# A change to a kernel

A Trainium2 kernel in Tile. Each change is traced through the code before it is run; then its result is given, and at the end why.

## The inputs

From the reference program:

~~~python
D_MODEL = 1024
BATCH = 1
SEQ = 256
DEPTH = 2
GRID_W = 64
CTX_LEN = 256
Q_BLOCK = 128
ROPE_THETA = 10000.0
NORM_EPS = 1e-6
N_MOD = 6
GQA_HEADS = 8
GQA_KV_HEADS = 2
GQA_GROUP = GQA_HEADS // GQA_KV_HEADS
GQA_HEAD_DIM = 64
GQA_WIDTH = GQA_HEADS * GQA_HEAD_DIM
LRU_WIDTH = 512
LRU_BLOCKS = 8
LRU_BLOCK_W = LRU_WIDTH // LRU_BLOCKS
CONV_WIDTH = 4
CONV_PAD = (1, 2)
LRU_C = 8.0
MLA_HEADS = 8
MLA_NOPE = 64
MLA_ROPE = 32
MLA_V = 64
MLA_Q_LORA = 384
MLA_KV_LORA = 256
MLA_WIDTH = MLA_HEADS * MLA_V
N_BRANCHES = 3
IN_WIDTHS = (GQA_WIDTH, GQA_KV_HEADS * GQA_HEAD_DIM, GQA_KV_HEADS * GQA_HEAD_DIM, LRU_WIDTH, LRU_WIDTH,
             MLA_Q_LORA, MLA_KV_LORA, MLA_ROPE, N_BRANCHES * D_MODEL)
IN_WIDTH = sum(IN_WIDTHS)
N_EXPERTS = 16
N_GROUPS = 4
EXPERTS_PER_GROUP = N_EXPERTS // N_GROUPS
TOPK_GROUPS = 1
GROUP_SCORE_TOPK = 2
TOP_K = 2
EXPERT_FF = 512
ROUTED_SCALE = 1.0
kernel_name = 'hybrid_gqa_rglru_mla_moe_prefix'
~~~

The reference program's inputs, by name, type and shape:

~~~text
x: float32 [1, 256, 1024]
c: float32 [1, 1024]
ctx: float32 [1, 256, 1024]
c_ctx: float32 [1024]
w_mod: float32 [2, 1024, 6144]
b_mod: float32 [2, 6144]
norm_mix: float32 [2, 1024]
norm_ffn: float32 [2, 1024]
w_in: float32 [2, 1024, 5536]
gqa_q_norm: float32 [2, 64]
gqa_k_norm: float32 [2, 64]
conv_w: float32 [2, 4, 512]
conv_b: float32 [2, 512]
lru_w_a: float32 [2, 2, 8, 64, 64]
lru_b_a: float32 [2, 2, 512]
lru_w_i: float32 [2, 2, 8, 64, 64]
lru_b_i: float32 [2, 2, 512]
lru_lam: float32 [2, 2, 512]
mla_q_a_norm: float32 [2, 384]
mla_w_qb: float32 [2, 384, 768]
mla_kv_a_norm: float32 [2, 256]
mla_w_kvb: float32 [2, 256, 1024]
w_branch_attn: float32 [2, 512, 1024]
w_branch_lru: float32 [2, 512, 1024]
w_branch_mla: float32 [2, 512, 1024]
w_out: float32 [2, 1024, 1024]
router_w: float32 [1024, 16]
router_bias: float32 [16]
moe_w_gate: float32 [2, 16, 1024, 512]
moe_w_up: float32 [2, 16, 1024, 512]
moe_w_down: float32 [2, 16, 512, 1024]
final_norm: float32 [1024]
~~~

## The kernel

This version passes the check below. Parts that the changes do not touch are left out, as marked.

~~~python
# ... lines 1 to 3 stand in the diff
import concourse.tile as tile
from concourse import mybir
from concourse.bass import ds
F32 = mybir.dt.float32
F32R = mybir.dt.float32r
BF = mybir.dt.bfloat16
I32 = mybir.dt.int32
AF = mybir.ActivationFunctionType
OP = mybir.AluOpType
# ... lines 13 to 19 left out
NE = 16
# ... lines 21 to 24 left out
WG = 2048
SPLIT = 512
NS = 2
ND = NE - NS
DCAP = (192,) + (128,) * 4 + (64,) * 9
ROWS = (NS * 128 + sum(DCAP), NE * 64)
# ... lines 31 to 36 stand in the diff
    ("cosg", 128), ("sing", 128), ("cosm", 64), ("sinm", 64),
    ("gqk", 512), ("iota", 128), ("rbias", 16), ("tok", 4), ("rw", 256),
    ("xe", 64), ("xi", 16), ("dcap", 14), ("dbase", 14), ("adj", 16),
]
_OFF, _o = {}, 0
for _n, _w in _FIELDS:
# ... lines 43 to 48 stand in the diff
        e = ctx.enter_context
        self.const = e(tc.tile_pool(name="const", bufs=1))
        self.small = e(tc.tile_pool(name="small", bufs=4))
        self.mp = e(tc.tile_pool(name="modp", bufs=2))
        self.wp = e(tc.tile_pool(name="wp", bufs=4))
        self.sp = e(tc.tile_pool(name="split", bufs=4))
        self.ps = e(tc.tile_pool(name="ps", bufs=1, space=PSUM))
# ... lines 56 to 61 stand in the diff
    def acc(self):
        return self.ps.tile([128, 512], F32, name="acc", bufs=4)
    def at(self):
        return self.ps.tile([128, 512], F32, name="at", bufs=2)
    def tp(self):
        return self.ps.tile([128, 512], F32, name="tp", bufs=2)
    def load(self, src, k):
        n = src.shape[-1]
        w = self.wp.tile([128, WG], F32, name="w")
        self.nc.sync.dma_start(w[:, :n], src)
        return w[:, :n].rearrange("p (k n) -> p k n", k=k)
    def copy(self, out, in_):
        self.flip ^= 1
        if self.flip:
# ... lines 76 to 81 stand in the diff
        nc.tensor.matmul(acc, ah, bl, start=False, stop=False)
        nc.tensor.matmul(acc, al, bh, start=False, stop=stop)
    def rstd(self, ss, n, width):
        nc = self.nc
        v = self.small.tile([128, 8], F32, name="rv")
        r = self.small.tile([128, 8], F32, name="rr")
# ... lines 88 to 90 left out
    def split(self, src):
        nc = self.nc
        m, n = src.shape[1:]
        h = self.sp.tile([128, SPLIT], F32R, name="wh")[:, :m * n].rearrange("p (m n) -> p m n", m=m)
        l = self.sp.tile([128, SPLIT], F32R, name="wl")[:, :m * n].rearrange("p (m n) -> p m n", m=m)
        nc.scalar.copy(h, src)
        nc.vector.tensor_sub(l, src, h.bitcast(F32))
        return h, l
    def proj_pairs(self, parts, lh, ll, evac):
        n = parts[0][0].shape[2]
        kc = sum(h.shape[1] for h, _ in parts)
        for pair in ((0, 1), (2, 3)):
            accs = {t: self.acc() for t in pair}
            kk = 0
            for h, l in parts:
                for k in range(h.shape[1]):
                    for t in pair:
                        a = slice(t * 128, (t + 1) * 128)
                        self.mm3(accs[t][:, :n], lh[:, kk, a], ll[:, kk, a], h[:, k, :], l[:, k, :],
                                 kk == 0, kk == kc - 1)
                    kk += 1
            for t in pair:
                evac(t, accs[t])
# ... lines 114 to 120 stand in the diff
        step = max(1, SPLIT // n)
        kk = 0
        for w in ws:
            for k0 in range(0, w.shape[1], step):
# ... lines 125 to 131 stand in the diff
        for t in tiles:
            evac(t, accs[t])
# ... lines 134 to 140 stand in the diff
            for i in range(4):
                k = k0 + i
                nc.tensor.matmul(a[:, :n], h[:, i, :], hh[:, k, t0:], start=k == 0, stop=False)
                nc.tensor.matmul(a[:, :n], h[:, i, :], hl[:, k, t0:], start=False, stop=False)
                nc.tensor.matmul(a[:, :n], l[:, i, :], hh[:, k, t0:], start=False, stop=k == kc - 1)
        return a[:, :n]
    def setup(self):
        nc, const = self.nc, self.const
        self.cp = const.tile([128, NCONST], F32, name="cp")
        nc.scalar.dma_start(self.cp, self.I["cpack"])
# ... lines 151 to 169 left out
        with self.pool("setup") as T:
# ... lines 171 to 181 left out
            nc.scalar.activation(x, z, AF.Exp, scale=-1.0)
# ... lines 183 to 197 left out
    def mod_group(self, l, g):
        for _ in self.mod_steps(l, g):
            pass
    def mod_steps(self, l, g):
        nc = self.nc
        bias = self.mp.tile([128, 512], F32, name="mb")
        nc.scalar.dma_start(bias, self.I["bmod"][l, g])
        ps = self.acc()
        for k in range(KC):
            w = self.load(self.I["wmod"][l, g, k], 4)
            for j in range(4):
                nc.tensor.matmul(ps[32 * j:32 * j + 32, :], self.cs[:, k, :], w[:, j, :],
# ... lines 210 to 216 stand in the diff
            yield
            return
        tp = self.tp().rearrange("p (q r) -> p q r", q=4)
        for q in range(4):
            nc.tensor.transpose(tp[:, q, :], row[:, q * 128:(q + 1) * 128], self.ident)
        v = tp.rearrange("p q (j r) -> p j q r", r=32)
        A = self.const.tile([128, 2, 8], F32, name=f"modA{l}")
        B = self.const.tile([128, 2, 8], F32, name=f"modB{l}")
        gm = self.c("gmix").rearrange("p (l j q) -> p l j q", l=2, j=2)[:, l]
        for s in range(2):
            Av = A[:, s].rearrange("p (j q) -> p j q", j=2)
# ... lines 228 to 230 left out
        self.modAB[l] = (A, B)
        yield
    def mod_row(self, dst, l, g, j0, s):
        t = self.modd[l][g - 1]
        src = bass.AP(tensor=t.tensor, offset=t.offset + (32 * j0 + s) * 512, ap=[[0, 128], [32 * 512, 2], [1, 512]])
        self.nc.gpsimd.dma_start(dst.rearrange("p (j n) -> p j n", j=2), src)
# ... lines 237 to 242 left out
    def first_h(self, hp):
        nc = self.nc
        self.xT = hp.tile([128, 8, 512], F32, name="xT", bufs=1)
        for t in range(4):
# ... lines 247 to 250 left out
            for k0 in (0, 4):
# ... lines 252 to 255 left out
                self.copy(self.xT[:, k0:k0 + 4, t * 128:(t + 1) * 128], tp.rearrange("p (k q) -> p k q", q=128))
    def first_mod(self, hh, hl):
        nc = self.nc
        A, B = self.modAB[0]
        for k in range(KC):
            f = self.xT[:, k]
            for s in range(2):
                c = slice(s * 256, (s + 1) * 256)
                if s:
                    nc.scalar.activation(f[:, c], f[:, c], AF.Identity, scale=A[:, s, k:k + 1], bias=B[:, s, k:k + 1])
                else:
                    nc.vector.tensor_scalar(f[:, c], f[:, c], A[:, s, k:k + 1], B[:, s, k:k + 1],
                                            op0=OP.mult, op1=OP.add)
            nc.scalar.copy(hh[:, k, :], f)
            nc.vector.tensor_sub(hl[:, k, :], f, hh[:, k, :].bitcast(F32))
    def next_h(self, hp, x, t, l, hh, hl):
        nc = self.nc
        A, B = self.modAB[l]
# ... lines 274 to 278 left out
        for k0 in (0, 4):
# ... lines 280 to 282 left out
            for k in range(k0, k0 + 4):
                c = slice((k - k0) * 128, (k - k0 + 1) * 128)
                if k % 2:
                    nc.scalar.activation(f[:, k], tp[:, c], AF.Identity, scale=A[:, s, k:k + 1], bias=B[:, s, k:k + 1])
                else:
                    nc.vector.tensor_scalar(f[:, k], tp[:, c], A[:, s, k:k + 1], B[:, s, k:k + 1],
                                            op0=OP.mult, op1=OP.add)
        c = slice(t * 128, (t + 1) * 128)
        nc.scalar.copy(hh[:, :, c], f)
        nc.vector.tensor_sub(hl[:, :, c], f, hh[:, :, c].bitcast(F32))
    def zero_extra(self, l):
        zt = self.mp.tile([128, 512], F32, name="mb")
        self.nc.gpsimd.memset(zt, 0.0)
# ... lines 296 to 302 stand in the diff
        q0 = 256 if lat else 0
        for pr, (ha, hb) in enumerate(pairs):
            pts = {h: pool.tile([128, 4, 256], F32, name="pt", bufs=2) for h in (ha, hb)}
            for qi in range(2):
                sc = {}
                for h in (ha, hb):
# ... lines 309 to 314 stand in the diff
                    ri = self.small.tile([128, 1], F32, name="ri")
                    p = pool.tile([128, 512], F32, name="p", bufs=3)
                    nc.vector.tensor_reduce(nm, sc[h][:, :nk], axis=AX.X, op=OP.max, negate=True)
                    nc.scalar.activation(p[:, :nk], sc[h][:, :nk], AF.Exp, bias=nm, accum_out=sm)
                    nc.vector.reciprocal(ri, sm)
                    nc.vector.tensor_scalar(p[:, :nk], p[:, :nk], ri, None, op0=OP.mult)
                    tp = self.tp()
                    for c in range(nkc):
                        nc.tensor.transpose(tp[:, c * 128:(c + 1) * 128], p[:, c * 128:(c + 1) * 128], self.ident)
                    self.copy(pts[h][:, :nkc, qi * 128:(qi + 1) * 128],
                              tp[:, :nk].rearrange("p (c q) -> p c q", q=128))
            o = self.acc()
            for c in range(nkc):
                for i, h in enumerate((ha, hb)):
# ... lines 329 to 335 stand in the diff
        nc = self.nc
        self.qT = G.tile([128, 4, 512], F32, name="qT")
        self.kT = G.tile([128, 2, 512], F32, name="kT")
        self.vg = G.tile([128, 4, 128], F32, name="vg")
        gqk = self.c("gqk").rearrange("p (l f d) -> p l f d", l=2, f=4)[:, l]
        tb = G.tile([128, 2, 2, 2, 64], F32, name="tb")
        gs = G.tile([128, 64], F32, name="gs")
# ... lines 343 to 375 left out
        def put_kv(t, a):
            self.copy(self.vg[:, t, :], a[:, 128:256])
# ... lines 378 to 380 left out
            dst = slice(t * 128, (t + 1) * 128)
            for i in range(2):
                for j in range(2):
                    self.copy(self.kT[j * 64:(j + 1) * 64, i, dst], tp[i * 64:(i + 1) * 64, :128])
        def put_q(t, a):
            qn = norm_rope(a, t, 8, 0)
            tp = self.tp()
            for i in range(4):
                nc.tensor.transpose(tp[:, i * 128:(i + 1) * 128], qn[:, i * 128:(i + 1) * 128], self.ident)
# ... lines 390 to 401 stand in the diff
        for m in range(4):
            if m % 2 == 0:
                w = self.load(self.I["wx"][l, m // 2], 16)
            a = self.proj_ch(w[:, m % 2 * 8:m % 2 * 8 + 8], hh, hl, 0)
            nc.scalar.copy(zxp[:, m, :, 1:257], a.rearrange("p (s t) -> p s t", s=2))
        n = 512 - t0
        for m in range(4):
            if m % 2 == 0:
                w = self.load(self.I["wy"][l, m // 2], 16)
            a = self.proj_ch(w[:, m % 2 * 8:m % 2 * 8 + 8], hh, hl, t0)
            s = T.tile([128, 512], F32, name="sq")
            nc.scalar.activation(s[:, :n], a, AF.Square)
# ... lines 414 to 421 stand in the diff
        nc.scalar.dma_start(lw.rearrange("p a b c d -> p (a b c d)"), self.I["wlru"][l])
        cw = self.c("convw").rearrange("p (l m j) -> p l m j", l=2, m=4)
        cb = self.c("convb").rearrange("p (l m) -> p l m", l=2)
        for m in range(4):
            u = T.tile([128, 512], F32, name="u")
            u2 = u.rearrange("p (s t) -> p s t", s=2)
            nc.vector.tensor_scalar(u2, zxp[:, m, :, 0:256], cw[:, l, m, 0:1], cb[:, l, m:m + 1],
                                    op0=OP.mult, op1=OP.add)
            for j in range(1, 4):
                nc.vector.scalar_tensor_tensor(u2, zxp[:, m, :, j:j + 256], cw[:, l, m, j:j + 1], u2,
# ... lines 432 to 436 left out
            for d in range(2):
                ix = (l * 2 + d) * 4 + m
                for gi, (dst, hb) in enumerate(((tr, self.hba), (ti, self.hbi))):
                    g = self.at()
                    for i in range(2):
                        s = slice(i * 64, (i + 1) * 64)
                        nc.tensor.matmul(g[s, :], lw[s, d, gi, m, :], u[s, :], start=True, stop=True)
                    nc.scalar.activation(dst[:, d, :], g, AF.Tanh, scale=0.5, bias=hb[:, ix:ix + 1])
# ... lines 445 to 450 stand in the diff
            nc.scalar.activation(b, b, AF.Sqrt)
# ... lines 452 to 457 stand in the diff
                y = x[:, d, s]
                return y[:, ::-1] if d else y
            for d in range(2):
# ... lines 461 to 471 stand in the diff
        cos = self.c("cosm").rearrange("p (t d) -> p t d", t=2)[:, t - 2]
        sin = self.c("sinm").rearrange("p (t a b d) -> p t a b d", t=2, a=2, b=2)[:, t - 2]
        v1 = t1[:, :nh].rearrange("p h (a b d) -> p h a b d", a=2, b=2)
        v0 = z.rearrange("p h (a b d) -> p h a b d", a=2, b=2)
        for a in range(2):
            for b in range(2):
# ... lines 478 to 481 left out
    def mla_in(self, l, M, T, hh, hl, tiles):
# ... lines 483 to 490 left out
        def norm(a, n, dst):
# ... lines 492 to 495 left out
            nc.vector.tensor_scalar(dst, a, r[:, 0:1], None, op0=OP.mult)
        def put_ck(t, a):
            nc.scalar.copy(self.kr[:, t, :], a[:, 256:288])
# ... lines 499 to 503 left out
        def flip(src, n, tl, g, dh, dl):
            t0 = tl[0] * 128
            for j in range(n):
                tp = self.tp()
                for t in tl:
                    nc.tensor.transpose(tp[:, t * 128:(t + 1) * 128], src[:, t, j * 128:(j + 1) * 128], self.ident)
                f = T.tile([128, 512], F32, name="mf")
                nc.vector.tensor_scalar(f[:, t0:], tp[:, t0:], g[:, j:j + 1], None, op0=OP.mult)
                nc.scalar.copy(dh[:, j, t0:], f[:, t0:])
# ... lines 513 to 522 stand in the diff
        kms, qms = {}, {}
        def put_k(t, a):
            km = T.tile([128, 4, 96], F32, name="km", bufs=4)
            a3 = a.rearrange("p (h d) -> p h d", d=128)
            self.copy(km[:, :, 0:64], a3[:, :, 0:64])
            nc.gpsimd.tensor_copy(km[:, :, 64:96], self.kr[:, t:t + 1, :].to_broadcast([128, 4, 32]))
            self.copy(vm[:, t], a3[:, :, 64:128])
            kms[t] = km
        def put_q(t, a):
            qm = T.tile([128, 4, 96], F32, name="km", bufs=4)
            nc.scalar.activation(qm.rearrange("p h d -> p (h d)"), a[:, :384], AF.Copy, scale=MLA_SCALE)
            if t >= 2:
                self.rope_m(T, qm[:, :, 64:96], t, 4)
            qms[t] = qm
        def flip(src, dst, tl):
            t0 = min(tl) * 128
            for h in range(4):
                tp = self.tp()
                for t in tl:
# ... lines 542 to 574 stand in the diff
        ws = [[self.load(self.I["wout"][l, n, i], 4) for i in range(2)] for n in range(2)]
        rt = self.routing_tiles(XP, nt)
        nf = self.I["nffn"]
        rw = self.c("rw").rearrange("p (k e) -> p k e", e=32)
        with self.pool("am", side="right") as T:
            G = {}
            def rows(s):
# ... lines 582 to 589 left out
                G[s] = (g1, A2, B2)
            ssq = {}
            def proj(s, n):
                cols = slice(n * 512, (n + 1) * 512)
                def put(t, a):
                    y = T.tile([128, 512], F32, name="ytmp")
                    nc.vector.scalar_tensor_tensor(y, a, 0.5, G[s][0][:, cols], op0=OP.mult, op1=OP.mult)
                    nc.vector.tensor_add(x[t][:, cols], x[t][:, cols], y)
# ... lines 598 to 604 stand in the diff
                lg = T.tile([128, 2, NE], F32, name="lg")
                for i in range(2):
                    t = 2 * s + i
                    ss = self.small.tile([128, 1], F32, name="ss")
                    nc.vector.tensor_add(ss, ssq[t][:, 0:1], ssq[t][:, 1:2])
                    r = self.rstd(ss, 1, D)
                    for n in range(2):
                        cols = slice(n * 512, (n + 1) * 512)
# ... lines 613 to 619 left out
                        nc.scalar.copy(h2T[:, n * 4:n * 4 + 4, i * 128:(i + 1) * 128],
                                       tp.rearrange("p (k q) -> p k q", q=128))
                    nc.gpsimd.dma_start(self.h2d[l][(t - tiles[0]) * 128:(t - tiles[0] + 1) * 128], h2[t])
# ... lines 623 to 634 left out
                self.choose(T, rt, lg, 2 * s - tiles[0])
# ... lines 636 to 665 left out
    def choose(self, T, rt, lg, i0):
        nc = self.nc
        V = nc.vector
        t2 = slice(i0, i0 + 2)
        def tl(name, *shape):
            return T.tile([128, 2] + list(shape), F32, name="c" + name)
        sc = tl("sc", NE)
        sel = tl("sel", NE)
        nc.scalar.activation(sc, lg, AF.Tanh, scale=0.5)
# ... lines 675 to 688 left out
        def first_max(src, n, dst):
# ... lines 690 to 696 left out
            V.tensor_tensor(dst, cd[:, :, :n], mx[:, :, None].to_broadcast([128, 2, n]), op=OP.is_equal)
# ... lines 698 to 702 left out
        o1, o2 = rt["oh1"][:, t2], rt["oh2"][:, t2]
        first_max(sel, NE, o1)
        V.scalar_tensor_tensor(sel, o1, -10.0 * BIG, sel, op0=OP.mult, op1=OP.add)
        first_max(sel, NE, o2)
        V.tensor_add(rt["asg"][:, t2], o1, o2)
        pr, w1, w2, tot = tl("pr", NE), tl("w1", 1), tl("w2", 1), tl("tot", 1)
        V.tensor_mul(pr, o1, sc)
        V.tensor_reduce(w1, pr, axis=AX.X, op=OP.add)
        V.tensor_mul(pr, o2, sc)
        V.tensor_reduce(w2, pr, axis=AX.X, op=OP.add)
# ... lines 713 to 716 left out
    def ranks(self, l, T, rt, i0):
        nc = self.nc
        V = nc.vector
        ps = self.at()
# ... lines 721 to 725 left out
        t2 = slice(i0, i0 + 2)
# ... lines 727 to 730 left out
        pr = T.tile([128, 2, NE], F32, name="spr2")
        V.scalar_tensor_tensor(st, rt["rk"][:, t2], float(NE), self.c("iota")[:, None, :NE].to_broadcast([128, 2, NE]),
                               op0=OP.mult, op1=OP.add)
        for oh, n in (("oh1", "pt1"), ("oh2", "pt2")):
            fl = T.tile([128, 2], F32, name="sfl2")
            V.tensor_mul(pr, st, rt[oh][:, t2])
            V.tensor_reduce(fl, pr, axis=AX.X, op=OP.add)
            V.tensor_copy(rt[n][:, t2], fl)
        for i in (i0, i0 + 1):
            for n in ("pt1", "pt2"):
# ... lines 741 to 744 left out
                rt["sc"].append(q)
    def slots(self, l, T, rt, nt):
# ... lines 747 to 760 left out
        else:
# ... lines 762 to 778 left out
            for dst, src in ((cap, "dcap"), (base, "dbase")):
                V.tensor_mul(cm, pm, self.c(src)[:, None, :].to_broadcast(full))
                V.tensor_reduce(dst[:, NS:], cm, axis=AX.X, op=OP.add)
# ... lines 782 to 791 left out
        on = T.tile([128, nb], F32, name="xon")
# ... lines 793 to 799 left out
        V.tensor_tensor_scan(po1, on, fl1, 0.0, op0=OP.mult, op1=OP.add)
# ... lines 801 to 808 left out
        pr = T.tile([128, nt, NE], F32, name="spr")
# ... lines 810 to 813 left out
        for j in range(XJ):
            V.scalar_tensor_tensor(pr, ra, 128.0 * j, dl[:, j][:, None, :].to_broadcast(full), op0=OP.is_ge, op1=OP.mult)
            V.tensor_add(sy, sy, pr)
        for oh, dst in (("oh1", "py1"), ("oh2", "py2")):
            V.tensor_mul(pr, sy, rt[oh])
            V.tensor_reduce(fl, pr, axis=AX.X, op=OP.add)
            V.tensor_copy(rt[dst], fl)
# ... lines 821 to 848 left out
    def pick(self, T, h2, cols, put):
        nc = self.nc
        nt = len(h2)
        oh = T.tile([128, len(h2), 128], F32, name="oh", bufs=1)
        iota = self.c("iota")
        for t in range(nt):
            for c, s in cols:
                nc.vector.tensor_scalar(oh[:, t, s], iota[:, :s.stop - s.start], c[:, t], None, op0=OP.is_equal)
        for k0 in (0, 4):
            tp = self.tp()
            for k in range(4):
                for t in range(nt):
                    nc.tensor.matmul(tp[:, k * 128:(k + 1) * 128], h2[t][:, (k0 + k) * 128:(k0 + k + 1) * 128],
                                     oh[:, t], start=t == 0, stop=t == nt - 1)
            put(k0, tp.rearrange("p (k q) -> p k q", q=128))
    def full_x(self, T):
# ... lines 865 to 867 left out
        def put(k0, t3):
            nc.scalar.copy(xh[:, k0:k0 + 4], t3)
            nc.vector.tensor_sub(xl[:, k0:k0 + 4], t3, xh[:, k0:k0 + 4].bitcast(F32))
        return xh, xl, put
    def full_gather(self, l, T, T2, idx):
        nc = self.nc
        xg = self.gather(l, T2, idx, 128)
        xh, xl, put = self.full_x(T)
        for k0 in (0, 4):
# ... lines 877 to 879 left out
            put(k0, tp.rearrange("p (k q) -> p k q", q=128))
        return xh, xl
    def full_in(self, T, x, ws):
# ... lines 883 to 885 left out
        for a, w2 in ((ga, ws[0]), (ua, ws[1])):
# ... lines 887 to 893 left out
    def full_out(self, T, Y, act, wd, dst):
# ... lines 895 to 901 left out
        nc.scalar.copy(ah, t3)
# ... lines 903 to 909 left out
        nc.scalar.copy(yo[:, 0:512], ya[0])
        nc.vector.tensor_copy(yo[:, 512:], ya[1])
        nc.gpsimd.dma_start(dst, yo)
# ... lines 913 to 921 left out
    def half_in(self, T, xT, ws):
        nc = self.nc
        a = self.acc()
        for k in range(8):
            for i in range(2):
                nc.tensor.matmul(a[i * 64:i * 64 + 64], xT[:, k], ws[i][k // 4][:, k % 4], start=k == 0, stop=k == 7,
# ... lines 928 to 932 left out
    def half_out(self, T, Y, act, wd, dst):
# ... lines 934 to 945 left out
        nc.scalar.copy(yo, a)
        for i in range(2):
            nc.gpsimd.dma_start(dst[:, i * 512:(i + 1) * 512], yo[i * 64:i * 64 + 64])
    def moe(self, l, rt, h2, hs):
        nc = self.nc
        I = self.I
# ... lines 952 to 957 left out
        else:
            plan = [(("e", e), 128, e * 128) for e in range(NS)]
            row = NS * 128
            by = []
            for p in range(ND):
                by.append((("p", p), DCAP[p], row))
                row += DCAP[p]
# ... lines 965 to 969 left out
        with ExitStack() as st:
# ... lines 971 to 974 left out
            if l == 0:
                for i in range(NS):
                    xh, xl, put = self.full_x(T)
                    self.pick(T, h2, [(rt["rm"][:, :, i:i + 1], slice(0, 128))], put)
                    xs0.append((xh, xl))
                hs.close()
            T2 = e(self.pool("moe2", 2))
            todo = []
            for (kind, i), n, row in plan:
                if kind == "e":
                    ws = [[self.wload(I[m][l, i, h], 2 if m == "moed" else 4) for h in range(2)] for m in names]
                    idx = None
                else:
                    ex = nc.values_load(rt["perm"][0:1, i:i + 1], engines=eng, min_val=0, max_val=NE - 1)
                    ws = [[self.wload(I[m][l][ds(ex, 1), h].rearrange("a p n -> p (a n)"), 2 if m == "moed" else 4)
# ... lines 990 to 992 left out
                if n >= 128:
                    xs = xs0[i] if idx is None else self.full_gather(l, T, T2, idx[0])
                    act = self.full_in(T, xs, ws)
                    new.append((self.full_out, T, act, ws[2], yd[row:row + 128]))
                if n % 128:
                    if idx is not None:
                        xs = self.half_gather(l, T2, idx[n // 128][:64])
                    else:
                        if i % 2 == 0:
                            xT = T2.tile([128, 8, 128], F32, name="xT")
                            self.pick(T, h2, [(rt["rm"][:, :, i + j:i + j + 1], slice(64 * j, 64 * j + 64))
# ... lines 1004 to 1006 left out
                    act = self.half_in(T, xs, ws)
                    new.append((self.half_out, T2, act, ws[2], yd[row + n - 64:row + n]))
                for f, P, act, wd, dst in todo:
                    f(P, T, act, wd, dst)
                todo = new
            for f, P, act, wd, dst in todo:
                f(P, T, act, wd, dst)
# ... lines 1014 to 1016 left out
            with self.tc.For_i(0, n, 1) as i:
# ... lines 1018 to 1022 left out
                ws = [[self.wload(I[m][l][ds(e, 1), h].rearrange("a p n -> p (a n)"), 2 if m == "moed" else 4)
                       for h in range(2)] for m in names]
                act = self.full_in(T, self.full_gather(l, T, T2, ix[:, 0:1]), ws)
                self.full_out(T, T, act, ws[2], yd[ds(i * 128 + ROWS[l], 128)])
    def combine(self, l, T, x, rt, i, t, g2):
        nc = self.nc
        ys = []
        for n in ("py1", "py2"):
# ... lines 1031 to 1033 left out
            ys.append(y)
        nc.scalar.activation(ys[0], ys[0], AF.Copy, scale=rt["w1"][:, i, :])
# ... lines 1036 to 1039 left out
    def xsrc(self, l, t):
        if l == 0:
            return (self.I["ctx"] if t < 2 else self.I["x"])[(t % 2) * 128:(t % 2 + 1) * 128]
        return self.xd[t * 128:(t + 1) * 128]
    def pool(self, name, bufs=1, **kw):
        return self.tc.tile_pool(name=name, bufs=bufs, reuse_waits="tile", **kw)
    def layer(self, l, mix, hh, hl, kv, finish):
        nc = self.nc
# ... lines 1048 to 1076 stand in the diff
            self.zero_extra(l)
# ... lines 1078 to 1088 stand in the diff
            hs = ExitStack()
            HP = hs.enter_context(self.pool("h2p", side="right"))
            h2 = {t: HP.tile([128, D], F32, name=f"h2{t}") for t in tiles}
            rt = self.after_mix(l, XP, tiles, mh, ml, x, h2)
            mg.close()
            mix.close()
            self.moe(l, rt, [h2[t] for t in tiles], hs)
            hs.close()
            return finish(x, rt)
    def hpair(self):
        mix = ExitStack()
        MX = mix.enter_context(self.pool("mix"))
        return (mix,) + tuple(MX.tile([128, 8, 512], F32R, name=n) for n in ("hh", "hl"))
    def run(self):
        nc = self.nc
        self.setup()
        mix, hh, hl = self.hpair()
        with self.pool("hpool") as hp:
            self.first_h(hp)
            self.mod_group(0, 0)
            self.mods = (s for l, g in ((0, 1), (0, 2), (1, 0), (1, 1), (1, 2)) for s in self.mod_steps(l, g))
            kv = self.split_kv(0)
            self.first_mod(hh, hl)
        def between(x, rt):
            mix, hh, hl = self.hpair()
            kv = self.split_kv(1)
            with self.pool("cmb") as T:
# ... lines 1116 to 1118 left out
                for t in range(4):
# ... lines 1120 to 1122 left out
                    self.next_h(T, x[t], t, 1, hh, hl)
            return mix, hh, hl, kv
        def last(x, rt):
            with self.pool("cmb") as T:
# ... lines 1127 to 1129 left out
                f = self.I["fnorm"]
# ... lines 1131 to 1138 left out
        state = self.layer(0, mix, hh, hl, kv, between)
# ... lines 1140 to 1143 left out
def _rope(np, dim):
    quarter = dim // 4
    f32 = np.float32
    inv = (f32(10000.0) ** (-np.arange(quarter, dtype=f32) / f32(quarter))).astype(f32)
    p = np.arange(256)
    r, c = (p // 64).astype(f32)[:, None] * inv, (p % 64).astype(f32)[:, None] * inv
    cos = np.concatenate([np.cos(r), np.cos(r), np.cos(c), np.cos(c)], 1)
    sin = np.concatenate([-np.sin(r), np.sin(r), -np.sin(c), np.sin(c)], 1)
    return cos.astype(f32), sin.astype(f32)
def pack(np, i):
    f32 = np.float32
    g = {k: np.asarray(v, dtype=f32) for k, v in i.items()}
    A = np.ascontiguousarray
    out = {}
    fld = {}
    def chan(a, lead):
        n = a.shape[-1] // 128
        a = a.reshape(lead + (n, 128))
        return np.moveaxis(a, -1, 0).reshape(128, -1)
    def rows(a):
        return np.broadcast_to(np.asarray(a, f32).reshape(1, -1), (128, np.size(a)))
    fld["ident"] = np.eye(128, dtype=f32)
    fld["tri"] = np.triu(np.ones((128, 128), f32), 1)
    fld["cs"] = np.stack([g["c_ctx"].reshape(8, 128), g["c"].reshape(8, 128)], -1).transpose(1, 0, 2).reshape(128, 16)
    fld["gmix"] = chan(g["norm_mix"], (2,))
    fld["convw"] = np.moveaxis(g["conv_w"].reshape(2, 4, 4, 128), 3, 0).transpose(0, 1, 3, 2).reshape(128, 32)
# ... lines 1170 to 1172 left out
    for n, dim in (("g", 64), ("m", 32)):
        cos, sin = _rope(np, dim)
        for nm, t in (("cos", cos), ("sin", sin)):
            fld[nm + n] = t.reshape(2, 128, dim).transpose(1, 0, 2).reshape(128, 2 * dim)
    def swap(a):
        return a.reshape(2, 2, 2, 16)[:, :, ::-1].reshape(2, 64)
    q, k = g["gqa_q_norm"], g["gqa_k_norm"]
    fld["gqk"] = rows(np.stack([q, swap(q), k, swap(k)], 1))
    fld["iota"] = rows(np.arange(128))
    fld["rbias"] = rows(g["router_bias"])
    fld["tok"] = (np.arange(128)[:, None] + 128 * np.arange(4)[None]).astype(f32)
    rw = np.zeros((128, 8, 32), f32)
    rw[:, :, :16] = g["router_w"].reshape(8, 128, 16).transpose(1, 0, 2)
    fld["rw"] = rw.reshape(128, 256)
    fld["xe"] = rows(np.tile(np.arange(16), XJ))
    fld["xi"] = rows(np.arange(1, XL + 1))
    fld["dcap"] = rows(np.array(DCAP))
    fld["dbase"] = rows(NS * 128 + np.cumsum((0,) + DCAP[:-1]))
    fld["adj"] = rows(np.arange(16)[::-1])
    out["cpack"] = A(np.concatenate([fld[n].reshape(128, w) for n, w in _FIELDS], 1).astype(f32))
    out["x"], out["ctx"] = A(g["x"][0]), A(g["ctx"][0])
    out["nffn"], out["fnorm"] = A(g["norm_ffn"]), A(g["final_norm"])
    w = g["w_mod"].reshape(2, 8, 128, 3, 2048)
    out["wmod"] = A(w.transpose(0, 3, 1, 2, 4))
    b = np.zeros((2, 3, 4, 32, 512), f32)
    b[:, :, :, 0:2] = g["b_mod"].reshape(2, 3, 4, 1, 512)
    out["bmod"] = b.reshape(2, 3, 128, 512)
    cuts = np.cumsum([512, 128, 128, 512, 512, 384, 256, 32])
    zq, zk, zv, zx, zy, zcq, zck, zkr, zg = np.split(g["w_in"], cuts, axis=2)
    def kp(a, h=1):
        l, kk, n = a.shape
        a = A(a.reshape(l, h, kk // 128 // h, 128, n).transpose(0, 1, 3, 2, 4)).reshape(l, h, 128, -1)
        return a if h > 1 else a[:, 0]
    def mkp(a):
        l, kk, n = a.shape
        a = a.reshape(l, kk // 128, 128, n // 256, 2, 128)
        return A(a.transpose(0, 3, 2, 4, 1, 5)).reshape(l, n // 256, 128, -1)
# ... lines 1210 to 1219 stand in the diff
    lw = np.stack([g["lru_w_a"], g["lru_w_i"]], 2)
    lw = lw.reshape(2, 2, 2, 4, 2, 64, 64).transpose(0, 4, 5, 1, 2, 3, 6)
    out["wlru"] = A(lw).reshape(2, 128, 1024)
    for n, m, kk in (("moeg", "moe_w_gate", 4), ("moeu", "moe_w_up", 4), ("moed", "moe_w_down", 2)):
        a = g[m]
        out[n] = A(a.reshape(2, 16, 2, kk, 128, -1).transpose(0, 1, 2, 4, 3, 5)).reshape(2, 16, 2, 128, 2048)
    return out
def kernel(**inputs):
    import numpy as np
    import concourse.bacc as bacc
    from concourse.bass_utils import run_bass_kernel_spmd
    nc = bacc.Bacc("TRN2", target_bir_lowering=False, num_devices=1)
    arrays = {f"in_{n}_dram": a for n, a in pack(np, inputs).items()}
    ins = {n[3:-5]: nc.dram_tensor(n, a.shape, mybir.dt.from_np(a.dtype), kind="ExternalInput").ap()
# ... lines 1234 to 1238 left out
    return r.results[0]["out_0_dram"].reshape(1, 256, D)
~~~

## The check

Each version is built for the chip and then run in the instruction-level simulator with its race detector on. The run must end, and the outputs must be finite and agree with the reference within bounds. A version can fail by a data race, a semaphore race, a deadlock, NaN or inf, wrong values, a read of memory that it has not written, or a refusal by the build. The simulator fills memory that was never written with NaN and refuses most reads of bytes that still belong to an earlier tile. Tile gives a tile its slot at its first write; tiles of one tag take their slots in the order in which the code first writes them, while other ready work may be reordered; a deadlock over slots is found when the kernel is built.

## Change 1, to the kernel above

~~~diff
--- before.py
+++ after.py
@@ -1,3 +1,5 @@
+import collections
+import itertools
 import math
 from contextlib import ExitStack
 import concourse.bass as bass
@@ -31,6 +33,7 @@
 XB = (9, 7)
 XL = 16
 XJ = 4
+FILL = ((0.25, 1.0, 0.5), (1.0, 2.0, 0.5))
 _FIELDS = [
     ("ident", 128), ("tri", 128), ("cs", 16), ("gmix", 16), ("convw", 32), ("convb", 8),
     ("ba", 16), ("bi", 16), ("lam", 16), ("gcq", 6), ("gckv", 4),
@@ -43,6 +46,11 @@
     _OFF[_n] = (_o, _w)
     _o += _w
 NCONST = _o
+def some(gen, n):
+    for i in range(n):
+        next(gen, None)
+        if i % 2:
+            yield
 class Net:
     def __init__(self, tc, ins, out, ctx):
         self.tc, self.nc, self.I, self.out, self.ctx = tc, tc.nc, ins, out, ctx
@@ -56,6 +64,7 @@
         self.dr = e(tc.tile_pool(name="dr", bufs=1, space=DRAM))
         self.flip = 0
         self.modAB = {}
+        self.units, self.rate, self.credit = iter(()), 0, 0
     def c(self, name):
         o, w = _OFF[name]
         return self.cp[:, o:o + w]
@@ -76,6 +85,17 @@
             self.nc.scalar.copy(out, in_)
         else:
             self.nc.vector.tensor_copy(out, in_)
+    def feed(self, rate, *units):
+        self.drain()
+        self.units, self.rate, self.credit = itertools.chain(*units), rate, 0.0
+    def fill(self):
+        self.credit += self.rate
+        while self.credit >= 1:
+            self.credit -= 1
+            next(self.units, None)
+    def drain(self):
+        for _ in self.units:
+            pass
     def mm3(self, acc, ah, al, bh, bl, start, stop):
         nc = self.nc
         nc.tensor.matmul(acc, ah, bh, start=start, stop=False)
@@ -114,7 +134,7 @@
     def split_kv(self, l):
         w = self.load(self.I["wkv"][l], 8)
         return [self.split(w[:, k:k + 2]) for k in range(0, 8, 2)]
-    def proj_tok(self, ws, lh, ll, tiles, evac):
+    def proj_tok(self, ws, lh, ll, tiles, evac, first=0):
         accs = {t: self.acc() for t in tiles}
         n = ws[0].shape[2]
         kc = sum(w.shape[1] for w in ws)
@@ -125,7 +145,7 @@
                 h, l = self.split(w[:, k0:min(k0 + step, w.shape[1])])
                 for k in range(h.shape[1]):
                     for t in tiles:
-                        a = slice(t * 128, (t + 1) * 128)
+                        a = slice((t - first) * 128, (t - first + 1) * 128)
                         self.mm3(accs[t][:, :n], lh[:, kk, a], ll[:, kk, a], h[:, k, :], l[:, k, :],
                                  kk == 0, kk == kc - 1)
                     kk += 1
@@ -134,7 +154,7 @@
     def proj_ch(self, w, hh, hl, t0):
         nc = self.nc
         a = self.acc()
-        n = 512 - t0
+        n = hh.shape[2] - t0
         kc = w.shape[1]
         for k0 in range(0, kc, 4):
             h, l = self.split(w[:, k0:k0 + 4])
@@ -210,7 +230,7 @@
                                  start=k == 0, stop=k == KC - 1, tile_position=(0, 32 * j))
             if k < KC - 1:
                 yield
-        row = self.mp.tile([128, 512], F32, name="mb")
+        row = bias
         nc.vector.tensor_add(row, ps, bias)
         if g:
             nc.gpsimd.dma_start(self.modd[l][g - 1], row)
@@ -296,7 +316,7 @@
         for b in range(XB[l]):
             for n in range(2):
                 self.nc.gpsimd.dma_start(self.yd[l][ROWS[l] + b * 128:ROWS[l] + (b + 1) * 128, n * 512:(n + 1) * 512], zt)
-    def attend(self, pool, lat, pairs, qT, kT, v, dst, p0):
+    def attend(self, pool, lat, pairs, qT, kT, v, dst, p0, t0):
         nc = self.nc
         nk = 512 if lat else 256
         nkc = nk // 128
@@ -309,6 +329,7 @@
                     sc[h] = self.at()
                     nc.tensor.matmul(sc[h][:, :nk], qT(h)[:, q0 + qi * 128:q0 + (qi + 1) * 128], kT(h)[:, :nk],
                                      start=True, stop=True)
+                self.fill()
                 for h in (ha, hb):
                     nm = self.small.tile([128, 1], F32, name="nm")
                     sm = self.small.tile([128, 1], F32, name="sm")
@@ -329,7 +350,7 @@
                     nc.tensor.matmul(o[i * 64:(i + 1) * 64, :256], v(c, h), pts[h][:, c, :], start=c == 0,
                                      stop=c == nkc - 1)
             oh, ol = dst
-            oh, ol = oh[:, p0 + pr, q0:q0 + 256], ol[:, p0 + pr, q0:q0 + 256]
+            oh, ol = oh[:, p0 + pr, q0 - t0:q0 - t0 + 256], ol[:, p0 + pr, q0 - t0:q0 - t0 + 256]
             nc.scalar.copy(oh, o[:, :256])
             nc.vector.tensor_sub(ol, o[:, :256], oh.bitcast(F32))
     def gqa_in(self, l, G, T, hh, hl, tiles, kv):
@@ -390,12 +411,12 @@
             self.copy(self.qT[:, :, t * 128:(t + 1) * 128], tp.rearrange("p (i q) -> p i q", q=128))
         self.proj_pairs(kv, hh, hl, put_kv)
         self.proj_tok([self.load(self.I["wq"][l, i], 4) for i in range(2)], hh, hl, tiles, put_q)
-    def gqa_attend(self, T, lat, og):
+    def gqa_attend(self, T, lat, og, t0):
         def part(h):
             return slice((h % 2) * 64, (h % 2) * 64 + 64)
         self.attend(T, lat, [(2 * i, 2 * i + 1) for i in range(4)],
                     lambda h: self.qT[part(h), h // 2, :], lambda h: self.kT[part(h), h // 4, :],
-                    lambda c, h: self.vg[:, c, (h // 4) * 64:(h // 4) * 64 + 64], og, 0)
+                    lambda c, h: self.vg[:, c, (h // 4) * 64:(h // 4) * 64 + 64], og, 0, t0)
     def lru_in(self, l, zxp, gl, T, hh, hl, t0):
         nc = self.nc
         nc.vector.memset(zxp, 0.0)
@@ -414,8 +435,8 @@
             nc.vector.tensor_scalar(s[:, :n], s[:, :n], 0.044715, 1.0, op0=OP.mult, op1=OP.add)
             nc.vector.tensor_mul(s[:, :n], s[:, :n], a)
             nc.scalar.activation(s[:, :n], s[:, :n], AF.Tanh, scale=GELU_C)
-            nc.vector.scalar_tensor_tensor(gl[:, m, t0:], s[:, :n], 1.0, a, op0=OP.add, op1=OP.mult)
-    def lru(self, l, zxp, gl, T, out, need_ctx):
+            nc.vector.scalar_tensor_tensor(gl[:, m], s[:, :n], 1.0, a, op0=OP.add, op1=OP.mult)
+    def lru(self, l, zxp, gl, T, out, t0):
         nc = self.nc
         oh, ol = out
         lw = T.tile([128, 2, 2, 4, 64], F32, name="lw", bufs=1)
@@ -445,6 +466,7 @@
                 hp, hn = self.hp4[:, ix:ix + 1], self.hn4[:, ix:ix + 1]
                 nc.scalar.activation(a[:, d, :], tr[:, d, :], AF.Exp, scale=hn, bias=hn)
                 nc.scalar.activation(tr[:, d, :], tr[:, d, :], AF.Tanh, scale=hp, bias=hp)
+                self.fill()
             nc.vector.tensor_mul(b, a, a)
             for d in range(2):
                 nc.vector.scalar_tensor_tensor(b[:, d], b[:, d], 1.0, tr[:, d], op0=OP.add, op1=OP.mult)
@@ -452,6 +474,7 @@
             for d in range(2):
                 nc.vector.scalar_tensor_tensor(ti[:, d], ti[:, d], 1.0, u, op0=OP.add, op1=OP.mult)
                 nc.vector.scalar_tensor_tensor(b[:, d], b[:, d], 0.5, ti[:, d], op0=OP.mult, op1=OP.mult)
+            self.fill()
             hs = T.tile([128, 2, 512], F32, name="lhs")
             cx, lt = slice(0, 256), slice(256, 512)
             def rv(x, d, s):
@@ -461,11 +484,11 @@
                 nc.vector.tensor_tensor_scan(rv(hs, d, cx), rv(a, d, cx), rv(b, d, cx), 0.0, op0=OP.mult, op1=OP.add)
                 end = hs[:, 0, 255:256] if d == 0 else hs[:, 1, 0:1]
                 nc.vector.tensor_tensor_scan(rv(hs, d, lt), rv(a, d, lt), rv(b, d, lt), end, op0=OP.mult, op1=OP.add)
-            t0 = 0 if need_ctx else 256
             nc.vector.tensor_add(hs[:, 0, t0:], hs[:, 0, t0:], hs[:, 1, t0:])
-            nc.vector.scalar_tensor_tensor(u[:, t0:], hs[:, 0, t0:], 0.5, gl[:, m, t0:], op0=OP.mult, op1=OP.mult)
-            nc.scalar.copy(oh[:, m, t0:], u[:, t0:])
-            nc.vector.tensor_sub(ol[:, m, t0:], u[:, t0:], oh[:, m, t0:].bitcast(F32))
+            nc.vector.scalar_tensor_tensor(u[:, t0:], hs[:, 0, t0:], 0.5, gl[:, m], op0=OP.mult, op1=OP.mult)
+            nc.scalar.copy(oh[:, m], u[:, t0:])
+            nc.vector.tensor_sub(ol[:, m], u[:, t0:], oh[:, m].bitcast(F32))
+            self.fill()
     def rope_m(self, T, z, t, nh):
         nc = self.nc
         t1 = T.tile([128, 4, 32], F32, name="rm")
@@ -513,10 +536,13 @@
                 nc.vector.tensor_sub(dl[:, j, t0:], f[:, t0:], dh[:, j, t0:].bitcast(F32))
         self.proj_tok([self.load(self.I["wck"][l, i], 4) for i in range(2)], hh, hl, range(4), put_ck)
         self.proj_tok([self.load(self.I["wcq"][l, i], 4) for i in range(2)], hh, hl, tiles, put_cq)
+        self.fill()
         flip(ckn, 2, list(range(4)), self.c("gckv")[:, 2 * l:2 * l + 2], self.ckh, self.ckl)
+        self.fill()
         flip(cqn, 3, list(tiles), self.c("gcq")[:, 3 * l:3 * l + 3], self.cqh, self.cql)
     def mla_half(self, l, half, T, tiles, om):
         nc = self.nc
+        t0 = tiles[0] * 128
         qmT = T.tile([96, 4, 512], F32, name="qmT", bufs=1)
         kmT = T.tile([96, 4, 512], F32, name="kmT", bufs=1)
         vm = T.tile([128, 4, 4, 64], F32, name="vm", bufs=1)
@@ -542,33 +568,47 @@
                     nc.tensor.transpose(tp[:96, t * 128:(t + 1) * 128], src[t][:, h, :], self.ident)
                 self.copy(dst[:, h, t0:], tp[:96, t0:])
         self.proj_tok([self.load(self.I["wkvb"][l, half], 2)], self.ckh, self.ckl, range(4), put_k)
+        self.fill()
         flip(kms, kmT, list(range(4)))
         self.proj_tok([self.load(self.I["wqb"][l, half], 3)], self.cqh, self.cql, tiles, put_q)
+        self.fill()
         flip(qms, qmT, list(tiles))
         for lat in ((False, True) if 0 in tiles else (True,)):
             self.attend(T, lat, [(0, 1), (2, 3)], lambda h: qmT[:, h, :], lambda h: kmT[:, h, :],
-                        lambda c, h: vm[:, c, h, :], om, half * 2)
-    def merge(self, l, T, b, hh, hl, o, t0, m, mh=None, ml=None):
+                        lambda c, h: vm[:, c, h, :], om, half * 2, t0)
+    def gates(self, l, b, hh, hl, t0, T, th):
         nc = self.nc
         n = 512 - t0
-        oh, ol = o
         for dt in range(8):
             if l == 0:
-                for _ in range(2):
-                    next(self.mods, None)
-            w = self.load(self.I["wgb"][l, b, dt], 12)
-            z = self.proj_ch(w[:, :8], hh, hl, t0)
-            th = T.tile([128, 512], F32, name="th")
-            nc.scalar.activation(th[:, :n], z, AF.Tanh, scale=0.5)
-            p = self.proj_ch(w[:, 8:], oh, ol, t0)
-            md = m[:, dt, t0:]
-            dst = th[:, :n] if b else md
-            nc.vector.scalar_tensor_tensor(dst, th[:, :n], 1.0, p, op0=OP.add, op1=OP.mult)
-            if b:
-                nc.vector.tensor_add(md, md, th[:, :n])
-            if b == 2:
-                nc.scalar.copy(mh[:, dt, t0:], md)
-                nc.vector.tensor_sub(ml[:, dt, t0:], md, mh[:, dt, t0:].bitcast(F32))
+                next(self.mods, None)
+            if dt % 2 == 0:
+                w = self.load(self.I["wg"][l, b, dt // 2], 16)
+            z = self.proj_ch(w[:, dt % 2 * 8:dt % 2 * 8 + 8], hh, hl, t0)
+            dst = th[:, dt] if th is not None else T.tile([128, n], F32, name="th")
+            nc.scalar.activation(dst, z, AF.Tanh, scale=0.5)
+            yield dst
+    def branch(self, l, b, o, T, th, m, mh=None, ml=None):
+        nc = self.nc
+        oh, ol = o
+        n = oh.shape[2]
+        for dt in range(8):
+            if dt % 4 == 0:
+                w = self.load(self.I["wb"][l, b, dt // 4], 16)
+            g = next(th)
+            p = self.proj_ch(w[:, dt % 4 * 4:dt % 4 * 4 + 4], oh, ol, 0)
+            md = m[:, dt]
+            if b == 0:
+                nc.vector.scalar_tensor_tensor(md, g, 1.0, p, op0=OP.add, op1=OP.mult)
+            else:
+                nc.vector.scalar_tensor_tensor(g, g, 1.0, p, op0=OP.add, op1=OP.mult)
+                if b == 1:
+                    nc.vector.tensor_add(md, md, g)
+                else:
+                    nc.vector.tensor_add(g, md, g)
+                    nc.scalar.copy(mh[:, dt], g)
+                    nc.vector.tensor_sub(ml[:, dt], g, mh[:, dt].bitcast(F32))
+            yield
     def after_mix(self, l, XP, tiles, mh, ml, x, h2):
         nc = self.nc
         nt = len(tiles)
@@ -598,7 +638,7 @@
                     if n == 0:
                         ssq[t] = self.small.tile([128, 2], F32, name="ssq")
                     nc.scalar.activation(h2[t][:, cols], x[t][:, cols], AF.Square, accum_out=ssq[t][:, n:n + 1])
-                self.proj_tok(ws[n], mh, ml, (2 * s, 2 * s + 1), put)
+                self.proj_tok(ws[n], mh, ml, (2 * s, 2 * s + 1), put, tiles[0])
             def post(s):
                 _, A2, B2 = G[s]
                 h2T = T.tile([128, 8, 256], F32, name="h2T")
@@ -1048,29 +1088,52 @@
         need_ctx = l == 0
         tiles = list(range(4)) if need_ctx else [2, 3]
         t0 = tiles[0] * 128
+        n = 512 - t0
         mg = ExitStack()
         MT = mg.enter_context(self.pool("mt", 2))
         MM = mg.enter_context(self.pool("mm"))
-        m = MM.tile([128, 8, 512], F32, name="m")
+        m = MM.tile([128, 8, n], F32, name="m")
+        ths = [m] + [MM.tile([128, 8, n], F32, name=f"th{b}") if l else None for b in (1, 2)]
+        gates = [self.gates(l, b, hh, hl, t0, MT, ths[b]) for b in range(3)]
+        ready = collections.deque()
+        def known(b):
+            return (ths[b][:, dt] for dt in range(8))
+        def ahead(gen, n):
+            for _ in range(n):
+                ready.append(next(gen))
+                yield
+        def turn(gen):
+            while True:
+                yield ready.popleft() if ready else next(gen)
         def pair(pool, b):
-            return tuple(pool.tile([128, 4, 512], F32R, name=f"o{p}{b}") for p in "hl")
+            return tuple(pool.tile([128, 4, n], F32R, name=f"o{p}{b}") for p in "hl")
         with self.pool("o0") as O0:
             o0 = pair(O0, 0)
             with self.pool("lruz") as Z:
                 zxp = Z.tile([128, 4, 2, 259], F32, name="zxp")
-                gl = Z.tile([128, 4, 512], F32, name="gl")
+                gl = Z.tile([128, 4, n], F32, name="gl")
                 with self.pool("gqa1") as G1, self.pool("gqa", 2) as G:
                     self.gqa_in(l, G1, G, hh, hl, tiles, kv)
                     self.lru_in(l, zxp, gl, G, hh, hl, t0)
+                    self.feed(FILL[l][0], gates[0])
                     if need_ctx:
-                        self.gqa_attend(G, False, o0)
-                    self.gqa_attend(G, True, o0)
+                        self.gqa_attend(G, False, o0, t0)
+                    self.gqa_attend(G, True, o0, t0)
                 right = ExitStack()
                 o1 = pair(right.enter_context(self.pool("o1", side="right")), 1)
+                rest = [self.units]
+                self.units = iter(())
+                more = [gates[1], gates[2]] if l else [some(self.mods, 16), ahead(gates[1], 2)]
+                self.feed(FILL[l][1], *rest, self.branch(l, 0, o0, MT, known(0), m), *more)
                 with self.pool("lru") as L:
-                    self.lru(l, zxp, gl, L, o1, need_ctx)
-            self.merge(l, MT, 0, hh, hl, o0, t0, m)
+                    self.lru(l, zxp, gl, L, o1, t0)
+            rest = [self.units]
+            self.units = iter(())
+            if l == 0:
+                self.units = rest[0]
+                self.drain()
         o2 = pair(right.enter_context(self.pool("o2", side="right")), 2)
+        self.feed(FILL[l][2], *rest, self.branch(l, 1, o1, MT, known(1) if l else turn(gates[1]), m))
         with self.pool("mla") as M:
             with self.pool("mla1", 2) as T:
                 self.mla_in(l, M, T, hh, hl, tiles)
@@ -1078,11 +1141,12 @@
             with self.pool("mla2", 2) as T:
                 for half in range(2):
                     self.mla_half(l, half, T, tiles, o2)
-        self.merge(l, MT, 1, hh, hl, o1, t0, m)
+        self.drain()
         mr = mg.enter_context(self.pool("mrg"))
-        mh = mr.tile([128, 8, 512], F32R, name="mh")
-        ml = mr.tile([128, 8, 512], F32R, name="ml")
-        self.merge(l, MT, 2, hh, hl, o2, t0, m, mh, ml)
+        mh = mr.tile([128, 8, n], F32R, name="mh")
+        ml = mr.tile([128, 8, n], F32R, name="ml")
+        self.feed(0, self.branch(l, 2, o2, MT, known(2) if l else gates[2], m, mh, ml))
+        self.drain()
         right.close()
         with self.pool("xp", side="right") as XP:
             x = {t: XP.tile([128, D], F32, name=f"x{t}") for t in tiles}
@@ -1210,10 +1274,10 @@
     out["wq"], out["wkv"] = kp(zq, 2), A(kp(np.concatenate([zk, zv], 2)))
     out["wck"], out["wcq"] = kp(np.concatenate([zck, zkr], 2), 2), kp(zcq, 2)
     out["wx"], out["wy"] = mkp(zx), mkp(zy)
-    gt = zg.reshape(2, 8, 128, 3, 8, 128).transpose(0, 3, 4, 2, 1, 5)
+    gt = zg.reshape(2, 8, 128, 3, 4, 2, 128).transpose(0, 3, 4, 2, 5, 1, 6)
+    out["wg"] = A(gt).reshape(2, 3, 4, 128, 2048)
     br = np.stack([g["w_branch_attn"], g["w_branch_lru"], g["w_branch_mla"]], 1)
-    br = br.reshape(2, 3, 4, 128, 8, 128).transpose(0, 1, 4, 3, 2, 5)
-    out["wgb"] = A(np.concatenate([gt, br], 4)).reshape(2, 3, 8, 128, 1536)
+    out["wb"] = A(br.reshape(2, 3, 4, 128, 2, 4, 128).transpose(0, 1, 4, 3, 5, 2, 6)).reshape(2, 3, 2, 128, 2048)
     out["wout"] = A(g["w_out"].reshape(2, 2, 4, 128, 2, 512).transpose(0, 4, 1, 3, 2, 5)).reshape(2, 2, 2, 128, 2048)
     out["wkvb"] = A(g["mla_w_kvb"].reshape(2, 2, 128, 2, 512).transpose(0, 3, 2, 1, 4)).reshape(2, 2, 128, 1024)
     out["wqb"] = A(g["mla_w_qb"].reshape(2, 3, 128, 2, 384).transpose(0, 3, 2, 1, 4)).reshape(2, 2, 128, 1152)
~~~

### Trace

1. Hunks in order.
- Imports, `FILL`, `some`, `self.units/rate/credit`, `feed`, `fill`, `drain`: a queue of generators advanced from inside other code.
- `proj_tok(..., first=0)`: columns of `lh/ll` are shifted by `first`. `proj_ch`: `n = hh.shape[2] - t0`.
- `mod_steps`: `row = bias`, tag `mb` in pool `modp`, bufs 2.
- `attend`, `gqa_attend`, `mla_half`: `t0` is subtracted from the destination columns; fills are added.
- `lru_in`, `lru`: `gl`, `oh`, `ol` are n wide; fills are added. `mla_in`: two fills.
- `merge` becomes `gates` (acc, tag `th`) and `branch` (acc, `m`, `mh`, `ml`).
- `after_mix`: `first=tiles[0]`.
- `layer`: widths n, `ths`, feeds, `ahead`, `turn`, drains.
- `pack`: `wgb` is split into `wg` and `wb`.

2. Host packing. Does `wg` match its reader? The transpose (0,3,4,2,5,1,6) gives [l, b, dt pair, partition, dt%2, k, column], 2·8·128 = 2048 per row. The reader loads with k=16 and takes `dt % 2 * 8` onward, eight chunks of 128. `wb` is reshaped [l,b,k,p,half,dt,col] and transposed to [l,b,half,p,dt,k,col], 4·4·128 = 2048. The reader takes `dt % 4 * 4`, four chunks. Both fit `WG = 2048`, so this closes.

3. Narrow widths. Layer 1 has t0 = 256 and n = 256. In `attend`, q0 = 256 writes columns 0:256 of `oh`. In `lru`, `u[:, 256:]` and `gl[:, m]` are both 256 wide. `branch` calls `proj_ch(..., oh, ol, 0)`, where n = 256. `after_mix` tiles 2 and 3 read `(t-2)*128`, inside 256. Layer 0 has t0 = 0 and n = 512, and its context and latent passes write 0:256 and 256:512. This closes.

4. `row = bias`. `nc.vector.tensor_add(row, ps, bias)` has output and second input at identical addresses, with one PSUM tensor input. The skill page on PSUM allows one such input. The output is elementwise in place, and the later DMA or transposes read `row` afterwards. This closes.

5. Gate buffers. `ths[0]` is `m`; for b = 0 the tanh is written to `m[:, dt]` and `branch` overwrites it in place. Is every `m[:, dt]` written before branch 0 reads it? `feed(FILL[l][1], *rest, self.branch(l, 0, ...))` puts the remainder of gates[0] ahead of branch 0. Yes. In layer 0, `ahead(gates[1], 2)` makes two `th` tiles in `MT`, which has 2 bufs. `turn` pops both before new ones are made, and the third `th` is made after branch step 0 has finished with the first. No slot cycle there.

6. Which state can stay open across a yield? `gates` and `branch` each call `proj_ch`, which opens and finishes its acc inside one step. `mod_steps` differs: `ps = self.acc()` is taken at k = 0, matmuls follow at k = 0..7 with a yield between, and `tensor_add(row, ps, bias)` comes after k = 7. A group takes 8 `next` calls (seven yields for k < 7, then the final one), and its acc slot is held from call 1 until call 8. The acc tag has 4 slots.

7. Count of `next(self.mods)` in layer 0. The old merge made 2·8 = 16 per branch, so it ended on a group boundary before MLA. Now:
- gates[0] makes 8: group (0,1) closes at call 8. In the GQA attention there are 2 passes · 4 pairs · 2 qi = 16 fills at 0.25, hence 4 units; the other 4 move to `rest`.
- The second feed holds 4 gate units, 8 branch units, `some(self.mods, 16)` with 8 units, and `ahead` with 2 units: 22. The LRU makes 4 fills for each m, 16 in all, at rate 1.0, hence 16 units. The remaining 6 are run by `self.units = rest[0]` and `self.drain()`.
- `some` makes calls 9 to 24: groups (0,2) and (1,0) close exactly at call 24.
- `ahead(gates[1], 2)` runs `gates` for dt = 0 and 1, each with `if l == 0: next(self.mods, None)`. These are calls 25 and 26.
Call 25 opens group (1,1): bias load, new acc, k = 0. Call 26 runs k = 1. After the drain this acc has six k steps outstanding.

8. Did the earlier places tolerate an open `ps`? In `attend`, `o = self.acc()` needs one acc beside it, and `proj_ch` one more: at most three of four. `lru` takes `at` tiles. Those places close.

9. MLA entry. `self.feed(FILL[l][2], ...)` drains an empty queue and sets the credit to 0. `mla_in` then reaches `self.proj_tok([self.load(self.I["wck"][l, i], 4) ...], hh, hl, range(4), put_ck)`, with no fill before it. It takes four accs. With kk outermost and t inner, all four stay live until kk = 7, and evacuation follows. Slots: `ps` holds 1, t = 0, 1, 2 take the other 3, and t = 3 must wait for `ps`.

10. Could the scheduler run the outstanding mod matmuls early to free `ps`? They need their own `w` tile, tag `w`, 4 slots, first written in code order. Here n = 288, so `step = max(1, 512 // 288)` = 1 and each k has its own `wh/wl` pair, 4 slots each. The k = 0 pair cannot be released because t = 3 has not read it. At most k = 0..3 are split, so the first wck tile may be freed, but the second wck tile stays held. The two wcq tiles come next and cannot be split, since the `wh` order puts wck k = 4..7 before them. That is three `w` slots held.

11. The next trips: the fill after wcq brings credit to 0.5, the fill after the first flip to 1.0, and branch step 0 loads `wb`. That takes the fourth `w` slot, and its split is also behind the blocked ones. Branch steps 0 and 1 pop `ready` and advance no mods; branch step 2 is the first to reach gates[1] dt = 2 and call 27. Its k = 2 weight load comes later still in `w` order, so it has no slot.

12. The cycle: t = 3's first matmul waits for the `ps` slot; `ps` waits for its k = 2..7 matmuls; these wait for a `w` slot; the `w` slots wait for splits; the splits wait for `wh/wl` of k = 0; those wait for t = 3's matmul. Unprinted opening lines of `mla_in` are unchanged, and the printed queue starts its credit at 0, so nothing shown closes group (1,1) first.

13. Layer 1. `self.mods` is not advanced there (`if l == 0`), and gate and branch units hold no acc across yields. A held `wb` or `wg` plus two wck tiles fits 4 slots. No fault there. The narrower tiles more than offset two extra 8 KiB `th` tiles, so space is not in question.

14. Weighing: packing, widths, gate hand-over and in-place adds close. The slot cycle over `acc` at the first four-tile `proj_tok` of layer 0's MLA does not depend on timing and survives reordering. The forecast is a deadlock found when the kernel is built.

Verdict before the run: it deadlocks (chance of passing: 5 in 100).

### Result

The version deadlocked.

~~~text
DeadlockException: Deadlock detected!
Tile wh_2638 (needed by I-2640, InstTensorCopy from kernel.py::116) is waiting for a slot of tag 'wh' (without tag= or offset=, a tile's tag is its name) of pool 'split' (bufs=4); all of that tag's slots are held by wh_2574, wh_2590, wh_2606, wh_2622.
Tile mb_11065 (needed by I-11066, InstMemset from kernel.py::315) is waiting for a slot of tag 'mb' (without tag= or offset=, a tile's tag is its name) of pool 'modp' (bufs=2); all of that tag's slots are held by mb_2460, mb_4338.
Tile acc_2573 (needed by I-2587, InstMatmult from kernel.py::101) is waiting for a slot of tag 'acc' (without tag= or offset=, a tile's tag is its name) of pool 'ps' (bufs=4); all of that tag's slots are held by acc_2462, acc_2570, acc_2571, acc_2572.
Tile w_3013 (needed by I-3014, InstDMACopy from kernel.py::80) is waiting for a slot of tag 'w' (without tag= or offset=, a tile's tag is its name) of pool 'wp' (bufs=4); all of that tag's slots are held by w_2568, w_2752, w_2754, w_2938.
If the tiles on a line above must be live at the same time, raise bufs= for their tag or give some of them another tag.
  line 1300, in kernel: with tile.TileContext(nc) as tc:
~~~

## Trying a fix

Step 12's cycle: `acc_2462` is the open group's `ps`, `acc_2573` tile t = 3, `wh_2574` to `wh_2622` k = 0..3, and `w_2568` the second wck half. `mb_2460` is that group's bias. Calls 25 to 32 must finish before MLA, so `some` takes them from gates[1].

~~~diff
--- before.py
+++ after.py
@@ -581,5 +581,5 @@
         n = 512 - t0
         for dt in range(8):
-            if l == 0:
+            if l == 0 and b != 1:
                 next(self.mods, None)
             if dt % 2 == 0:
@@ -1124,5 +1124,5 @@
                 rest = [self.units]
                 self.units = iter(())
-                more = [gates[1], gates[2]] if l else [some(self.mods, 16), ahead(gates[1], 2)]
+                more = [gates[1], gates[2]] if l else [some(self.mods, 24), ahead(gates[1], 2)]
                 self.feed(FILL[l][1], *rest, self.branch(l, 0, o0, MT, known(0), m), *more)
                 with self.pool("lru") as L:
~~~

The 40 calls become 8 in gates[0], 24 in `some` and 8 in gates[2]. Call 32 closes group (1,1) before MLA; group (1,2) opens only after it, so both four-tile projections have all four accs. The second feed has 26 units: 16 run in the LRU and 10 in the drain. No tile grows. The remaining risk is a later fault in layer 1 that the deadlock hid. Chance of passing: 86 in 100.

The patched version passed the check.

The patched version passed the build and the simulator; it was not run on a chip. The patch cures the deadlock and gives up spreading group (1,1) over the steps of `gates[1]`. "must finish before MLA" is too strong: those calls could also come after MLA. "both four-tile projections" is false: layer 0's MLA has six, namely `wck`, `wcq`, and `wkvb` and `wqb` in each half.

## Why change 1 failed

The deciding rule is the stated one that tiles of a tag are first written in code order: the mod group's next weight load comes behind the `w` tiles that the blocked projection holds up, so reordering cannot free its acc. Before the change only branch 0's `merge` came before layer 0's MLA, and its 16 calls were two whole groups, so no mod acc was open there.

On a chip. The build stops while the instructions are being ordered, so no program exists and nothing reaches a chip.

The trace in hindsight. The forecast was right, and steps 7 and 9 to 12 decided it. Steps 6 and 7 take eight k steps from the printed `wmod` packing, since the value of `KC` is left out. Steps 9 and 12 rest partly on the left-out opening lines of `mla_in`; the result shows that nothing there closes the group.

To carry over. When a generator that holds a pool slot across yields is advanced from inside other code, count its `next` calls up to each place that holds several tiles of that tag at once. Confirm that the count ends on a group boundary there, that the slots suffice for the held tiles and that place together, or that the rest of the group waits for nothing that the place holds up.
